# A change to a kernel

A Trainium2 kernel in raw Bass. Each change is traced through the code before it is run; then its result is given, and at the end why.

## The inputs

From the reference program:

~~~python
D_MODEL = 1024
BATCH = 1
SEQ = 256
DEPTH = 2
CHUNK = 64
Q_BLOCK = 128
HEAD_DIM = 64
RMS_EPS = 1e-6
A_HEADS = 4
A_V_DIM = 2 * HEAD_DIM
B_HEADS = 8
IDX_HEADS = 4
IDX_DIM = HEAD_DIM
TOPK_MAX = 256
C_HEADS = D_MODEL // HEAD_DIM
C_LEFT_CHUNKS = 8
C_BAND = (C_LEFT_CHUNKS + 1) * CHUNK
C_REL_CLIP = 128
T5_BUCKETS = 32
T5_MAX_DIST = 1024
T5_HEADS = A_HEADS + B_HEADS
N_GROUPS = 4
EXPERTS_PER_GROUP = 8
N_EXPERTS = N_GROUPS * EXPERTS_PER_GROUP
EXPERT_TOPK = 2
D_EXPERT = D_MODEL // 2
N_EVEN = (DEPTH + 1) // 2
N_ODD = DEPTH // 2
AB_WIDTHS = (A_HEADS * 2 * HEAD_DIM, A_HEADS * 2 * HEAD_DIM, A_HEADS * A_V_DIM,
             B_HEADS * HEAD_DIM, HEAD_DIM, HEAD_DIM, IDX_HEADS * IDX_DIM, IDX_DIM, IDX_HEADS)
AB_SPLITS = tuple(sum(AB_WIDTHS[:i + 1]) for i in range(len(AB_WIDTHS) - 1))
AB_IN = sum(AB_WIDTHS)
AB_OUT = A_HEADS * A_V_DIM + B_HEADS * HEAD_DIM
NEG = -1e30
kernel_name = "hybrid_chunk_causal_diff_dsa_band_hmoe"
def setup_inputs(seed: int = 0) -> dict:
    key = jax.random.key(seed)
    ks = jax.random.split(key, 20)
    f32 = jnp.float32
    def nrm(k, shape, fan_in):
        return jax.random.normal(k, shape, f32) * (fan_in ** -0.5)
    def gain(k, shape):
        return 1.0 + 0.02 * jax.random.normal(k, shape, f32)
    return {
        "x": jax.random.normal(ks[0], (BATCH, SEQ, D_MODEL), f32),
        "t5_bias": 0.2 * jax.random.normal(ks[1], (T5_BUCKETS, T5_HEADS), f32),
        "ln_mix": gain(ks[2], (DEPTH, D_MODEL)),
        "ln_ffn": gain(ks[3], (DEPTH, D_MODEL)),
        "ln_final": gain(ks[4], (D_MODEL,)),
        "ab_w_in": nrm(ks[5], (N_EVEN, D_MODEL, AB_IN), D_MODEL),
        "ab_w_out": nrm(ks[6], (N_EVEN, AB_OUT, D_MODEL), AB_OUT),
        "diff_lambda": 0.1 * jax.random.normal(ks[7], (N_EVEN, 4, HEAD_DIM), f32),
        "diff_subln": gain(ks[8], (N_EVEN, A_V_DIM)),
        "c_w_in": nrm(ks[9], (N_ODD, D_MODEL, 3 * C_HEADS * HEAD_DIM), D_MODEL),
        "c_w_out": nrm(ks[10], (N_ODD, C_HEADS * HEAD_DIM, D_MODEL), C_HEADS * HEAD_DIM),
        "c_rel_bias": 0.2 * jax.random.normal(ks[11], (N_ODD, 2 * C_REL_CLIP + 1, C_HEADS), f32),
        "moe_w_rg": nrm(ks[12], (DEPTH, D_MODEL, N_GROUPS), D_MODEL),
        "moe_b_rg": 0.01 * jax.random.normal(ks[13], (DEPTH, N_GROUPS), f32),
        "moe_w_re": nrm(ks[14], (DEPTH, D_MODEL, N_EXPERTS), D_MODEL),
        "moe_b_re": 0.01 * jax.random.normal(ks[15], (DEPTH, N_EXPERTS), f32),
        "moe_w_gate": nrm(ks[16], (DEPTH, N_EXPERTS, D_MODEL, D_EXPERT), D_MODEL),
        "moe_w_up": nrm(ks[17], (DEPTH, N_EXPERTS, D_MODEL, D_EXPERT), D_MODEL),
        "moe_w_down": nrm(ks[18], (DEPTH, N_EXPERTS, D_EXPERT, D_MODEL), D_EXPERT),
    }
def setup_inputs(seed=0):
    import zlib
    import numpy as np
    out = dict(_drawn_inputs(seed))
    spreads = {}
    factors = {'ln_final': 2.867, 'moe_b_rg': 7.136, 'moe_b_re': 2.922}
    for name, (base, spread) in spreads.items():
        noise = np.random.default_rng([zlib.crc32(name.encode()), seed]).standard_normal(out[name].shape)
        drawn = base * np.exp(spread * noise) if base else spread * noise
        out[name] = __import__('jax').numpy.asarray(drawn.astype(out[name].dtype))
    for name, factor in factors.items():
        out[name] = (out[name] * factor).astype(out[name].dtype)
    return out
~~~

## The kernel

This version passes the check below. Parts that the changes do not touch are left out, as marked.

~~~python
from contextlib import ExitStack
import numpy as np
import concourse.bass as bass
from concourse import mybir
FP32 = mybir.dt.float32
INT32 = mybir.dt.int32
ALU = mybir.AluOpType
ACT = mybir.ActivationFunctionType
AX = mybir.AxisListType
P = 128
SEQ, D, DEPTH = 256, 1024, 2
NT = SEQ // P
NK = D // P
CHUNK = 64
EPS = 1e-6
A_HEADS, B_HEADS, C_HEADS, IDX_HEADS, HD = 4, 8, 16, 4, 64
A_V = 2 * HD
# ... lines 18 to 23 left out
GROUPS, PER_GROUP, TOP_EXPERTS = 4, 8, 2
EXPERTS = GROUPS * PER_GROUP
F = D // 2
NF = F // P
ROUTES = GROUPS + EXPERTS
CW = 256
# ... lines 30 to 35 left out
OUT_CHUNKS = D * NK // SLOT_W
KPC = NK // OUT_CHUNKS
AT_ONCE = 2
SLOTS = P // AT_ONCE
PAIRS = EXPERTS // AT_ONCE
MAX_PASSES = SEQ // SLOTS
PEELED = 2
LAST = 3
PICKED = SEQ * TOP_EXPERTS
UP_CHUNKS = 4
# ... lines 46 to 48 left out
BW = BL + 1
PICKS = NT * AT_ONCE
UNITS = 16
ATT = 3
# ... lines 53 to 80 left out
ORDER = ([8, 9, 6, 7, 0, 2, 4, 1, 3, 5], [8, 0, 4, 1, 5, 9, 2, 6, 10, 3, 7, 11])
# ... lines 82 to 91 left out
    for pos, c in enumerate(ORDER[layer]):
# ... lines 93 to 103 left out
                out.append(("step", step, None))
                step += 1
    return out + [("step", n, None) for n in range(step, UNITS + FLUSH)]
# ... lines 107 to 114 stand in the diff
def by_dve(layer, pos):
    return ORDER[layer][pos] in BY_DVE[layer]
def copies(layer, pos):
    return sum(by_dve(layer, n) == by_dve(layer, pos) for n in range(pos + 1))
def build(nc, x, t5, ln_mix, ln_ffn, ln_final, ab_in, ab_out, lam, subln, c_in, c_out, rel,
          w_rg, b_rg, w_re, b_re, w_gate, w_up, w_down, consts, hot_t5, hot_rel, out):
    ctx = ExitStack()
    with ctx:
# ... lines 123 to 126 left out
        def per_layer(name):
            return [sem(f"{name}{l}") for l in range(DEPTH)]
# ... lines 129 to 131 left out
        acts = sb("acts", [P, 2 * NT * D + 4 * P + SEQ])
        bias = sb("bias", [P, C_HEADS, SEQ])
        mix = sb("mix", [P, 6144])
# ... lines 135 to 137 left out
        drop0 = sb("drop0", [P, P])
        sm = sb("sm", [P, 128])
        more_passes = sb("more_passes", [1, 1], INT32)
        PS = ctx.enter_context(nc.psum_tensor("PS", [P, 8, 512], FP32))
        bounce = nc.dram_tensor("bounce", [DEPTH, C_HEADS, BW], FP32, kind="Internal")
        wo = places[:, CHUNKS:PLACES, :].rearrange("p c (k n) -> p c k n", n=D)
# ... lines 144 to 150 stand in the diff
        flip = kon[:, P:2 * P]
        before = kon[:, 2 * P:3 * P]
        ones = kon[:, 3 * P:4 * P]
        def at(base, *shape):
            n = int(np.prod(shape))
            ap = mix[:, base:base + n]
            if len(shape) == 2:
                ap = ap.rearrange("p (a b) -> p a b", b=shape[1])
            if len(shape) == 3:
                ap = ap.rearrange("p (a b c) -> p a b c", b=shape[1], c=shape[2])
            return ap
# ... lines 162 to 165 left out
        vB = at(5120, NT, HD)
        wI = at(5248, NT, IDX_HEADS)
        sublnb = at(5256, A_V)
# ... lines 169 to 194 stand in the diff
        pT = gain.rearrange("p (a n) -> p a n", a=2)
        raw = bias[:, :, :].rearrange("p a n -> p (a n)")
# ... lines 197 to 232 left out
        s_gain, s_ss, s_ms, s_rs, s_xn = sem("gain_in"), sem("squares"), sem("mean_sq"), sem("rstd"), sem("normed")
        s_turn, s_td, s_ta = sem("turned"), sem("turned_dve"), sem("turned_act")
# ... lines 235 to 246 left out
        s_lg, s_rd, s_re, s_ch, s_rk = (sem("route_logits"), sem("route_diff"), sem("route_exp"), sem("chosen"), sem("ranked"))
        s_go = per_layer("routed")
        s_used = per_layer("chunks_used")
        s_now, s_pk, s_pw = per_layer("columns_copied"), sem("picked"), per_layer("pick_weighted")
        s_wt, s_base = sem("weights_known"), sem("bases_known")
        s_g, s_xa, s_xd = sem("gathered"), sem("gathered_act"), sem("gathered_dve")
        s_xg, s_pkt, s_pkT = per_layer("xg_ready"), per_layer("pick_turned"), per_layer("pickT_ready")
# ... lines 254 to 257 left out
        s_lT, s_lc = sem("route_products"), sem("route_copied")
# ... lines 259 to 268 left out
        def _(sp):
# ... lines 270 to 292 left out
            def chunk(l, pair, i, c):
                n = once(i, c)
                signal = s_place[l][place_of(i, c)] if n is None else s_once[n]
                src, j = block_of(c)
                if n == 0:
                    w = SLOT_W // AT_ONCE
                    for e in range(AT_ONCE):
                        sp.dma_start(slot(i, c, e), src[l, pair, j // 2, :, j % 2, e * w:(e + 1) * w]).then_inc(signal, 16)
                    return
                sp.dma_start(whole(i, c), src[l, bass.ds(pair, 1), j // 2, :, j % 2].rearrange("o p n -> p (o n)")).then_inc(signal, 16)
# ... lines 303 to 307 left out
            for l in range(DEPTH):
# ... lines 309 to 324 left out
                for c in range(OUT_CHUNKS):
                    if l:
                        sp.wait_ge(s_used[0], trips * CHUNKS - left_at(CHUNKS + c))
                    w_out(l, c)
                for c in range(CHUNKS):
                    if c < IN_CHUNKS[l]:
                        sp.wait_ge(s_proj[l], c + 1)
# ... lines 332 to 334 left out
                sp.wait_ge(s_lo, UNITS * l + UNITS)
                if l == 0:
                    sp.wait_ge(s_ssa, 3 * 4)
                for c in range(OUT_CHUNKS + 1, OUT_CHUNKS + 1 + IN_BIAS):
                    chunk(l, 1, 1, c)
# ... lines 340 to 346 stand in the diff
                for c in range(OUT_CHUNKS + ONCE, CHUNKS):
                    sp.wait_ge(s_used[l], used_before(1, c))
                    chunk(l, 1, 1, c)
                for i in range(2, ROUND):
                    if l == 0 and i == 3:
                        sp.wait_ge(s_used[0], CHUNKS + OUT_CHUNKS + 1 + IN_BIAS)
                        sp.dma_start(bias[:, :, :], raw_rows(1, C_HEADS)).then_inc(s_z[1], 16)
                    for c in range(0, CHUNKS, 2):
                        sp.wait_ge(s_used[l], used_before(i, c + 1))
                        two_chunks(l, i, i, c)
                sp.wait_ge(s_go[l], 1)
                trips = sp.snap(sp.value_load(more_passes[0:1, 0:1], min_val=0, max_val=MAX_PASSES - 1) * PAIRS + PAIRS)
                with sp.Fori(0, trips // ROUND - 1) as g:
                    for i in range(ROUND, 2 * ROUND):
                        for c in range(0, CHUNKS, 2):
                            sp.wait_ge(s_used[l], g * (ROUND * CHUNKS) + used_before(i, c + 1))
# ... lines 363 to 369 stand in the diff
        def _(pool):
            pool.memset(half, -0.5).then_inc(s_half, 1)
            def rstd_of(n, t):
                pool.wait_ge(s_ss, 2 * n + t + 1)
                pool.tensor_scalar(rstd[:, t:t + 1], ss[:, t:t + 1], 1.0 / D, EPS, ALU.mult, ALU.add).then_inc(s_ms, 1)
# ... lines 375 to 381 left out
            for l in range(DEPTH):
                if l == 0:
                    for n in range(4):
                        cols = slice(2 * n, 2 * n + 2)
# ... lines 386 to 396 left out
                def pick_rows(i, first=False):
# ... lines 398 to 407 left out
                    for t in range(NT):
                        for e in range(AT_ONCE):
                            pool.tensor_scalar(pickw[:, t, e * SLOTS:(e + 1) * SLOTS], now_slots, now[:, t, e:e + 1],
                                               now_w[:, t, e:e + 1], ALU.is_equal, ALU.mult).then_inc(s_pw[l], 1)
# ... lines 412 to 415 left out
                pool.wait_ge(s_go[l], 1)
# ... lines 417 to 422 left out
            for t in range(NT):
                rstd_of(2 * DEPTH, t)
        @block.scalar
        def _(act):
# ... lines 427 to 433 stand in the diff
            def turn_copy(j, t):
                act.wait_ge(s_turn, 4 * j + 2 * t + 2)
                act.activation(xT[:, 4:8, t * P:(t + 1) * P], PS[:, 2 * t + 1].rearrange("p (k n) -> p k n", k=4), ACT.Copy)\
                    .then_inc(s_ta, 1)
# ... lines 438 to 441 left out
            def exps(l, u):
                act.wait_ge(s_lo, UNITS * l + u + 1)
                n = unit_of(l, u)[3]
                for j in range(2):
                    act.activation(att[:, u % ATT, j, 0:n], att[:, u % ATT, j, 0:n], ACT.Exp, bias=nmax[:, u % ATT, j:j + 1],
                                   accum_out=den[:, 2 * u + j:2 * u + j + 1]).then_inc(s_ex, 1)
# ... lines 448 to 480 left out
            def mixer(l):
                for what, n, _ in events(l):
# ... lines 483 to 489 left out
                        spread_copy()
                    elif what == "index":
# ... lines 492 to 498 stand in the diff
                            exps(l, n)
                        if output_due(n) and unit_of(l, n - FLUSH)[0] == "a":
# ... lines 501 to 504 left out
            act.dma_start(kon[:, :], consts).then_inc(s_kon, 16)
# ... lines 506 to 515 left out
            act.activation(rows_rel, PS[0:C_HEADS, 5, 0:BW], ACT.Copy).then_inc(s_vecsb, 1)
            act.wait_ge(s_lred, 2)
            act.activation(lsum[:, 2:4], lsum[:, 0:2], ACT.Exp).then_inc(s_lexp, 1)
            for l in range(DEPTH):
# ... lines 520 to 525 left out
                if l == 0:
                    for t in range(NT):
# ... lines 528 to 579 stand in the diff
                load_gain(2 * l + 2)
                act.wait_ge(s_go[l], 1)
                more = act.value_load(more_passes[0:1, 0:1], min_val=0, max_val=MAX_PASSES - 1)
# ... lines 583 to 594 left out
        def _(dve):
            chain = [0]
            def link(ins):
                chain[0] += 1
                ins.then_inc(s_dve, 1)
                dve.wait_ge(s_dve, chain[0])
# ... lines 601 to 608 left out
            def turn_copy(j, t):
                dve.wait_ge(s_turn, 4 * j + 2 * t + 1)
                dve.tensor_copy(xT[:, 0:4, t * P:(t + 1) * P], PS[:, 2 * t].rearrange("p (k n) -> p k n", k=4)).then_inc(s_td, 1)
# ... lines 612 to 701 left out
            def gained(l, t, b):
                dve.wait_ge(s_h, 4 * l + 2 * t + b + 1)
                if t == 0 and b == 0:
# ... lines 705 to 711 stand in the diff
                dve.wait_ge(s_rs, 2 * (2 * l + 1) + t + 1)
                dve.tensor_scalar(xn[:, t], xn[:, t], rstd[:, t:t + 1], None, ALU.mult)
            rsm_view = lambda o, n: rsm[:, o:o + NT * n].rearrange("p (t n) -> p t n", n=n)
            group, upg = rsm_view(48, GROUPS), rsm_view(56, GROUPS)
            es, sel, t8 = rsm_view(64, PER_GROUP), rsm_view(80, PER_GROUP), rsm_view(96, 8)
# ... lines 717 to 722 stand in the diff
                return group[:, t].unsqueeze(2).broadcast_to((P, GROUPS, PER_GROUP))
            def route(l, t):
                def col(a):
                    return a[:, t:t + 1]
                dve.wait_ge(s_lg, NT * l + t + 1)
                if t == 0:
                    dve.wait_ge(s_br, 16 * 4)
                link(dve.scalar_tensor_tensor(lg[:, t], PS[:, 6 + t, P:P + ROUTES], rstd[:, t:t + 1], br[:, l], ALU.mult, ALU.add))
                link(dve.tensor_reduce(col(gm), lg[:, t, 0:GROUPS], AX.X, ALU.max))
                dve.tensor_scalar(rd_g[:, t], lg[:, t, 0:GROUPS], col(gm), None, ALU.subtract).then_inc(s_rd, 1)
                link(dve.tensor_scalar(group[:, t], lg[:, t, 0:GROUPS], col(gm), None, ALU.is_equal))
                link(dve.tensor_tensor_scan(upg[:, t], group[:, t], group[:, t], 0.0, ALU.add, ALU.max))
                link(dve.scalar_tensor_tensor(group[:, t], upg[:, t], 1.0, group[:, t], ALU.is_le, ALU.mult))
                g4 = by_expert(t)
                link(dve.tensor_tensor(ge(prod[:, t]), ge(lg[:, t, GROUPS:ROUTES]), g4, ALU.mult))
                link(dve.tensor_reduce(es[:, t], prod[:, t].rearrange("p (g e) -> p e g", g=GROUPS), AX.X, ALU.add))
                link(dve.max(t8[:, t], es[:, t]))
                dve.tensor_scalar(rd_e[:, t], es[:, t], t8[:, t, 0:1], None, ALU.subtract).then_inc(s_rd, 1)
                dve.tensor_scalar(sam[:, t], es[:, t], t8[:, t, 1:2], None, ALU.is_equal)
                link(dve.tensor_scalar(mor[:, t], es[:, t], t8[:, t, 1:2], 0.0, ALU.is_gt, ALU.add, accum_out=col(cnt)))
                link(dve.tensor_tensor_scan(upe[:, t], sam[:, t], sam[:, t], 0.0, ALU.add, ALU.max))
# ... lines 744 to 751 stand in the diff
                ee = re_e[:, t]
                dve.wait_ge(s_re, 2 * NT * l + 2 * t + 1)
                link(dve.tensor_reduce(col(gs), re_g[:, t], AX.X, ALU.add))
                dve.wait_ge(s_re, 2 * NT * l + 2 * t + 2)
                link(dve.tensor_tensor(ee, ee, sel[:, t], ALU.mult))
                link(dve.tensor_reduce(col(es1), ee, AX.X, ALU.add))
                link(dve.tensor_tensor(col(fac), col(es1), col(gs), ALU.mult))
                link(dve.reciprocal(col(fac), col(fac)))
                link(dve.tensor_scalar(ee, ee, col(fac), None, ALU.mult))
                ins = dve.tensor_tensor(ge(comb[:, t]), by_expert(t), ee.unsqueeze(1).broadcast_to((P, GROUPS, PER_GROUP)), ALU.mult)
                if known is None:
# ... lines 763 to 804 stand in the diff
            dve.wait_ge(s_vec, 1)
            dve.tensor_copy(rows_t5, PS[0:A_HEADS + B_HEADS, 4, 0:BW]).then_inc(s_vecsb, 1)
            dve.wait_ge(s_lamin, 32)
            for j in range(2):
                link(dve.tensor_tensor(lamb[:, 2 * j], lamb[:, 2 * j], lamb[:, 2 * j + 1], ALU.mult))
                dve.tensor_reduce(lsum[:, j:j + 1], lamb[:, 2 * j], AX.X, ALU.add).then_inc(s_lred, 1)
# ... lines 811 to 814 left out
            for l in range(DEPTH):
# ... lines 816 to 820 left out
                if l == 0:
                    for t in range(NT):
                        dve.wait_ge(s_turn, 4 + 2 * t + 1)
# ... lines 824 to 826 left out
                gained(l, 0, 0)
                residual(l, 1)
# ... lines 829 to 846 stand in the diff
                    dve.tensor_tensor(hid, PS[:, 3], hid, ALU.mult).then_inc(s_hi[l], 1)
                    dve.wait_ge(s_pkt[l], i + 1)
                    dve.tensor_copy(pickT, PS[:, 3, 0:NT * P].rearrange("p (t n) -> p t n", t=NT)).then_inc(s_pkT[l], 1)
                    dve.wait_ge(s_used[l], i * CHUNKS + CHUNKS)
                    dve.tensor_copy(ye[:, 512:1024], PS[:, 7]).then_inc(s_yd[l], 1)
                experts(0)
                experts(1)
                dve.wait_ge(s_go[l], 1)
# ... lines 855 to 862 left out
                for q in range(4):
                    t, cols = q // 2, slice(512 * (q % 2), 512 * (q % 2) + 512)
                    dve.wait_ge(s_sca[l], q + 1)
                    dve.tensor_tensor(h[:, t, cols], PS[:, Y_BANK[q]], h[:, t, cols], ALU.add).then_inc(s_add[l], 1)
                dve.wait_ge(s_add[l], 4)
            for t in range(NT):
                for b in range(2):
                    scaled(2 * DEPTH, t, slice(512 * b, 512 * b + 512))
        @block.tensor
# ... lines 872 to 882 stand in the diff
                pe.wait_ge(s_ta, turns[0] + t - 1)
            def turn_bias(l, b, bank):
                mm(PS[:, bank], flip, bias[:, 2 * b:2 * b + 2, :], start=True, stop=True).then_inc(s_flip[l], 1)
            def copied(l, c):
                pos = ORDER[l].index(c)
                pe.wait_ge((s_pd if by_dve(l, pos) else s_pa)[l], copies(l, pos))
            def project_tile(l, pos, quarter):
                half, ks = quarter // 2, range(quarter % 2 * NK // 2, (quarter % 2 + 1) * NK // 2)
                c = ORDER[l][pos]
                w = place(pos).rearrange("p (k n) -> p k n", n=CW)
                bank = PS[:, 6 + pos % 2]
                if quarter == 0:
                    pe.wait_ge(s_place[l][pos], 16)
                    if pos >= 2:
                        copied(l, ORDER[l][pos - 2])
                if c not in (4, 5) if l == 0 else c < 8:
                    m = min(P, IN_WIDTH[l] - c * CW - half * P)
                    for k in ks:
                        last = mm(bank[0:m, half * SEQ:(half + 1) * SEQ], w[:, k, half * P:half * P + m], xT[:, k, :],
# ... lines 902 to 964 left out
            def values(l, u):
# ... lines 966 to 975 left out
                if kind == "a":
                    copied(0, 4 + i // 2)
                    for kt in range(n // P):
                        last = mm(PS[:, 4 + qt, i % 2 * A_V:(i % 2 + 1) * A_V], pT[:, u % 2, kt * P:(kt + 1) * P],
                                  vA[:, kt, i * A_V:(i + 1) * A_V], start=(kt == 0), stop=(kt == n // P - 1))
                else:
# ... lines 982 to 985 left out
                    for kt in range(n // P):
                        for j in range(2):
                            hd, o = 2 * i + j, (j * (n // P) + kt) * P
                            last = mm(PS[j * HD:(j + 1) * HD, 4 + u % 2, 0:P],
                                      vB[:, kt] if kind == "b" else vC[:, kt, hd * HD:(hd + 1) * HD],
                                      pT[:, u % 2, o:o + P], start=(kt == 0), stop=(kt == n // P - 1))
                last.then_inc(s_pv, 1)
            def out_part(l, q, part, signal=False):
                t, b = q // 2, q % 2
                for m in part:
                    k = OUT_ORDER[l][m]
                    if q == 0:
                        pe.wait_ge(s_place[l][CHUNKS + k // KPC], 16)
                    if l:
                        src = qkC[:, k]
                    else:
                        src = qB[:, k - 4] if k >= 4 else xT[:, k]
                    last = mm(PS[:, OUT_BANK[q]], src[:, t * P:(t + 1) * P], wo[:, k // KPC, k % KPC, 512 * b:512 * b + 512],
                              start=(m == 0), stop=(m == NK - 1))
                    if q == 3 and m % KPC == KPC - 1:
                        last.then_inc(s_od[l], 1)
                    elif m == NK - 1:
                        last.then_inc(s_od[l], 1)
            def early_out(l, n):
                q, part = n // 2, range(n % 2 * EARLY // 2, (n % 2 + 1) * EARLY // 2)
# ... lines 1011 to 1022 left out
            def mixer(l):
                for what, n, quarter in events(l):
# ... lines 1025 to 1040 left out
                    elif what == "step":
# ... lines 1042 to 1045 left out
                        elif n - UNITS < EARLY:
                            early_out(l, n - UNITS)
                        if 2 <= n <= UNITS + 1:
# ... lines 1049 to 1099 stand in the diff
                    w = [slot(n, c, e).rearrange("p (k n) -> p k n", k=KPU) for e in range(AT_ONCE)]
# ... lines 1101 to 1107 stand in the diff
                    chunk_there(n, 2 * UP_CHUNKS + k, rounds)
                    w = [slot(n, 2 * UP_CHUNKS + k, e) for e in range(AT_ONCE)]
                    for b in range(2):
                        for e in range(AT_ONCE):
                            last = mm(PS[e * SLOTS:(e + 1) * SLOTS, 6 + b, :], hidT[:, k, e * SLOTS:(e + 1) * SLOTS],
                                      w[e][:, 512 * b:512 * b + 512], start=(k == 0), stop=(k == NF - 1))
                    last.then_inc(s_used[l], 1)
                def scatter(q, first=False, final=False):
                    t, b = q // 2, q % 2
                    last = mm(PS[:, Y_BANK[q]], pickT[:, t], ye[:, 512 * b:512 * b + 512], start=first, stop=final)
                    if final:
                        last.then_inc(s_sca[l], 1)
# ... lines 1120 to 1123 left out
                def pair(i, n, rounds=0, first=False, second=False):
# ... lines 1125 to 1131 left out
                    for k in range(NF):
                        last = nc.tensor.transpose(PS[:, 2, k * P:(k + 1) * P], hid[:, k * P:(k + 1) * P], ident)
                    last.then_inc(s_ht[l], 1)
# ... lines 1135 to 1138 left out
                    for t in range(NT):
                        last = nc.tensor.transpose(PS[:, 3, t * P:(t + 1) * P], pickw[:, t], ident)
                    last.then_inc(s_pkt[l], 1)
# ... lines 1142 to 1149 stand in the diff
                    pair(n, n)
                pe.wait_ge(s_go[l], 1)
                more = pe.value_load(more_passes[0:1, 0:1], min_val=0, max_val=MAX_PASSES - 1)
# ... lines 1153 to 1166 left out
                ye_there(rounds * ROUND + 2 * ROUND - 1)
                for q in range(4):
                    scatter(q, final=True)
# ... lines 1170 to 1176 stand in the diff
                mixer(l)
                late = range(EARLY, NK)
# ... lines 1179 to 1189 left out
                if l == 0:
                    turned()
# ... lines 1192 to 1209 stand in the diff
def shape_constants():
    import math
# ... lines 1212 to 1259 left out
~~~

## The check

Each version is built for the chip and then run in the instruction-level simulator with its race detector on. The run must end, and the outputs must be finite and agree with the reference within bounds. A version can fail by a data race, a semaphore race, a deadlock, NaN or inf, wrong values, a read of memory that it has not written, or a refusal by the build. The simulator fills memory that was never written with NaN and refuses most reads of bytes that still belong to an earlier tile. The race detector takes semaphore waits and drains, with what follows from them, as order. Queue order serves between TensorE's matmuls and transposes, except in the row-tile case below; on another engine it does not order a compute instruction's write after an earlier compute instruction's read, whatever the distance. It also counts as data races, when nothing orders them, two engines on one PSUM bank and 32-partition quadrant, reads included; two matmuls from different row tiles of one tiling mode into one bank and quadrant; and two Pool instructions in which different Q7 cores both read or both write the same 16 partitions, the cores being counted from each operand's start partition. A wait on an engine's compute instruction covers its earlier compute instructions. Most reads of SBUF or PSUM bytes last written under another tensor's name are refused, padding included.

## Change 1, to the kernel above

~~~diff
--- before.py
+++ after.py
@@ -107,8 +107,11 @@
 OUT_ORDER = ([4, 5, 6, 7, 0, 1, 2, 3], [0, 1, 2, 3, 4, 5, 6, 7])
 EARLY = 4
 OUT_BANK = (6, 7, 4, 5)
-GATHER_BANK = (0, 1, 2, 3, 6, 7, 0, 1)
-BLOCK = (4, 5, 6, 7, 0, 2, 1, 3)
+GATHER_BANK = ((0, 1, 2, 3), (5, 6, 7, 4))
+PER_BANK = 2
+AREA = SLOTS * (AT_ONCE + 1)
+COPIES = AT_ONCE * NT
+FIRST_COPIES = NK // PER_BANK * COPIES
 Y_BANK = (0, 1, 4, 5)
 def output_due(n):
     return n >= FLUSH and (n - FLUSH) % 2 == 1
@@ -144,7 +147,7 @@
         xn = acts[:, 0:NT * D].rearrange("p (t n) -> p t n", t=NT)
         xT = acts[:, NT * D:2 * NT * D].rearrange("p (k n) -> p k n", k=NK)
         kon = acts[:, 2 * NT * D:2 * NT * D + 4 * P + SEQ]
-        xg_all = acts[:, 0:NK * PICKED].rearrange("p (b n) -> p b n", b=NK)
+        sorted_x = [acts[:, NT * D:2 * NT * D], acts[:, 0:NT * D]]
         gain = gain_att[:, 0:D]
         att = gain_att[:, D:].rearrange("p (u a n) -> p u a n", u=ATT, a=2)
         ident = kon[:, 0:P]
@@ -169,26 +172,27 @@
         lamb = at(5384, 4, HD)
         qkC = at(0, 16, SEQ)
         vC = at(4096, NT, D)
-        xg = at(0, NK, P)
-        hid = at(1024, F)
+        xg = at(0, NK, AREA)
+        ye = at(2560, D)
+        pick = at(2560, NT, SEQ)
+        logT = at(2560 + SEQ, NT, P)
+        known = at(3072, NT, 2 * EXPERTS + 1)
+        pickw = at(3584, NT, AT_ONCE * SLOTS)
+        pickT = at(3840, NT, P)
+        rank = at(4096, NT, EXPERTS)
+        comb = at(4160, NT, EXPERTS)
+        tables = at(4224, 3, MAX_PASSES * EXPERTS).bitcast(INT32)
+        hid = at(4608, F)
         hidT = gain_att[:, SLOT_W:SLOT_W + F].rearrange("p (a b) -> p a b", a=NF)
-        ye = at(2560, D)
-        logT = at(2560, NT, P)
-        pick_all = at(2560, NT, PICKED)
-        pickw = at(3840, NT, AT_ONCE * SLOTS)
-        pickT = at(4096, NT, P)
-        rank = at(4352, NT, EXPERTS)
-        comb = at(4416, NT, EXPERTS)
-        chose = at(4480, NT, EXPERTS)
-        lg = at(4544, NT, ROUTES)
-        prod = at(4616, NT, EXPERTS)
-        rsm = at(4680, 256)
+        lg = at(4608, NT, ROUTES)
+        prod = at(4680, NT, EXPERTS)
+        rsm = at(4744, 192)
+        chose_before = at(4936, NT, 2 * EXPERTS + 1)
+        late, both, early = (at(5066 + 2 * j, NT) for j in range(3))
         rd_g, re_g, rd_e, re_e = (rsm[:, o:o + NT * n].rearrange("p (t n) -> p t n", t=NT)
                                   for o, n in ((0, GROUPS), (8, GROUPS), (16, PER_GROUP), (32, PER_GROUP)))
-        now, now_w, now_slots = at(4936, NT, AT_ONCE), at(4940, NT, AT_ONCE), at(4944, SLOTS)
-        pos, counts, starts = at(3584, NT, EXPERTS), at(3648, EXPERTS), at(3680, EXPERTS)
-        bases_f, bases = at(3712, MAX_PASSES * EXPERTS), drop0[0:1, :].bitcast(INT32)
-        late, both, early, early2 = (at(5008 + 2 * j, NT) for j in range(4))
+        now, now_w = (drop0[:, o:o + NT * AT_ONCE].rearrange("p (t n) -> p t n", t=NT) for o in (0, 4))
+        now_slots = drop0[:, 8:8 + SLOTS]
         isc, cand, over, same = (bias[:, 12 + j] for j in range(4))
         sqa = bias[:, 12:16]
         drop = [drop0[:, :], over]
@@ -340,7 +344,7 @@
                 for m in range(OUT_CHUNKS):
                     sp.wait_ge(s_od[l], 3 + m + 1)
                     chunk(l, 1, 1, OUT_ORDER[l][m * KPC] // KPC)
-                sp.wait_ge(s_xn, 4 * l + 4)
+                sp.wait_ge(s_xn, 5 * l + 5)
                 chunk(l, 1, 1, OUT_CHUNKS + 1 + IN_BIAS)
                 sp.wait_ge(s_ss, 2 * (2 * l + 1) + 2)
                 chunk(l, 1, 1, OUT_CHUNKS)
@@ -363,7 +367,7 @@
                             two_chunks(l, (g * ROUND + i) % PAIRS, i, c)
             for q in range(2 * NT):
                 t, cols = q // 2, slice(q % 2 * D // 2, (q % 2 + 1) * D // 2)
-                sp.wait_ge(s_xn, 2 * 4 + q + 1)
+                sp.wait_ge(s_xn, DEPTH * 5 + q + 1)
                 sp.dma_start(out[0, t * P:(t + 1) * P, cols], xn[:, t, cols]).then_inc(s_final, 16)
             sp.wait_ge(s_final, 16 * 2 * NT)
         @block.gpsimd
@@ -427,7 +431,7 @@
             gains = [ln_mix[0:1], ln_ffn[0:1], ln_mix[1:2], ln_ffn[1:2], ln_final.rearrange("(a d) -> a d", a=1)]
             def load_gain(n):
                 if n:
-                    act.wait_ge(s_xn, 2 * n)
+                    act.wait_ge(s_xn, 5 * (n // 2) + 2 * (n % 2))
                 act.dma_start(gain, gains[n].broadcast_to((P, D))).then_inc(s_gain, 16)
             def squares(n, t, junk):
                 act.activation(junk, h[:, t], ACT.Square, accum_out=ss[:, t:t + 1]).then_inc(s_ss, 1)
@@ -492,7 +496,7 @@
                         index_relu(n)
                     elif what == "step":
                         if n == 0:
-                            act.wait_ge(s_xn, 4 * l + 2)
+                            act.wait_ge(s_xn, 5 * l + 2)
                         if 2 <= n <= UNITS + 1:
                             probs_copy(l, n - 2)
                         if n < UNITS:
@@ -528,52 +532,58 @@
                         act.wait_ge(s_turn, 4 + 2 * t + 2)
                         act.activation(xT[:, 2:4, t * P:(t + 1) * P], PS[:, 2 * t + 1, 0:2 * P].rearrange("p (k n) -> p k n", k=2),
                                        ACT.Copy).then_inc(s_ta, 1)
+                def exps_of(t):
+                    for j, (a, b) in enumerate(((rd_g, re_g), (rd_e, re_e))):
+                        act.wait_ge(s_rd, 2 * NT * l + 2 * t + j + 1)
+                        act.activation(b[:, t], a[:, t], ACT.Exp).then_inc(s_re, 1)
                 for t in range(NT):
                     act.wait_ge(s_h, 4 * l + 2 * t + 2)
                     squares(2 * l + 1, t, mix[:, (4 + t) * D:(5 + t) * D])
                     turn_copy(2 * l + 2, t)
                     act.wait_ge(s_lT, NT * l + t + 1)
                     act.activation(logT[0:ROUTES, t], PS[0:ROUTES, 6 + t, 0:P], ACT.Copy).then_inc(s_lc, 1)
-                    for j, (a, b) in enumerate(((rd_g, re_g), (rd_e, re_e))):
-                        act.wait_ge(s_rd, 2 * NT * l + 2 * t + j + 1)
-                        act.activation(b[:, t], a[:, t], ACT.Exp).then_inc(s_re, 1)
-                def gathered_copy(k):
-                    act.wait_ge(s_g, NK * l + (NK if k >= 6 else k + 1))
-                    act.activation(xg_all[:, BLOCK[k]], PS[:, GATHER_BANK[k]], ACT.Copy).then_inc(s_xa, 1)
-                def base_of(i, e):
-                    return act.value_load(bases[0:1, bass.ds(i * AT_ONCE + e, 1)], min_val=0, max_val=PICKED)
-                def window(base, e, blocks=slice(0, NK)):
-                    src = acts[:, bass.ds(base, NK * PICKED)].rearrange("p (b n) -> p b n", b=NK)
-                    act.activation(xg[:, blocks, e * SLOTS:(e + 1) * SLOTS], src[:, blocks, 0:SLOTS], ACT.Copy).then_inc(s_xg[l], 1)
+                    if t == 0:
+                        exps_of(0)
+                def gathered_copy(b):
+                    act.wait_ge(s_g, NK * l + b + 1)
+                    act.activation(sorted_x[0][:, b * 512:(b + 1) * 512], PS[:, GATHER_BANK[0][b]], ACT.Copy).then_inc(s_xa, 1)
+                def entries_of(i, e):
+                    return [act.value_load(tables[0:1, j, bass.ds(i * AT_ONCE + e, 1)], min_val=0, max_val=(SEQ, SLOTS, SEQ)[j])
+                            for j in range(3)]
+                def ranges(entries, ready, blocks=slice(0, NK), first_of_all=False):
+                    for e in range(AT_ONCE):
+                        first, to, second = entries[e]
+                        for t, start, at_col in ((0, first, e * SLOTS), (1, second, to + e * SLOTS)):
+                            src = acts[:, bass.ds(start + (NT * D if t == 0 else 0), NK * SEQ)].rearrange("p (b n) -> p b n", b=NK)
+                            dst = mix[:, bass.ds(at_col, NK * AREA)].rearrange("p (b n) -> p b n", b=NK)
+                            if not (first_of_all and e == t == 0):
+                                act.wait_ge(s_xg[l], ready + 2 * e + t)
+                            act.activation(dst[:, blocks, 0:SLOTS], src[:, blocks, 0:SLOTS], ACT.Copy).then_inc(s_xg[l], 1)
                 def experts(i, first=False, final=False):
                     if not final:
-                        base = [base_of(i + 1, e) for e in range(AT_ONCE)]
+                        entries = [entries_of(i + 1, e) for e in range(AT_ONCE)]
                     act.wait_ge(s_used[l], i * CHUNKS + UP_CHUNKS)
                     if not first:
                         act.wait_ge(s_ht[l], i)
                     act.activation(hid, PS[:, 2], ACT.Silu).then_inc(s_si[l], 1)
                     if not final:
                         act.wait_ge(s_used[l], i * CHUNKS + 2 * UP_CHUNKS)
-                        for e in range(AT_ONCE):
-                            window(base[e], e)
+                        ranges(entries, i * COPIES + FIRST_COPIES)
                     act.wait_ge(s_ht[l], i + 1)
                     act.activation(hidT, PS[:, 2].rearrange("p (k n) -> p k n", k=NF), ACT.Copy).then_inc(s_hT[l], 1)
                     act.wait_ge(s_used[l], i * CHUNKS + CHUNKS)
                     act.activation(ye[:, 0:512], PS[:, 6], ACT.Copy).then_inc(s_ya[l], 1)
-                gathered_copy(0)
-                gathered_copy(2)
-                act.wait_ge(s_base, l + 1)
-                base = [base_of(0, e) for e in range(AT_ONCE)]
-                act.wait_ge(s_xa, 4 * l + 2)
-                act.wait_ge(s_xd, 4 * l + 2)
-                for e in range(AT_ONCE):
-                    window(base[e], e, slice(4, 8))
-                gathered_copy(4)
-                gathered_copy(6)
-                act.wait_ge(s_xa, 4 * l + 4)
-                act.wait_ge(s_xd, 4 * l + 4)
-                for e in range(AT_ONCE):
-                    window(base[e], e, slice(0, 4))
+                for b in range(NK // PER_BANK):
+                    gathered_copy(b)
+                exps_of(1)
+                act.wait_ge(s_base, 2 * l + 2)
+                entries = [entries_of(0, e) for e in range(AT_ONCE)]
+                for b in range(NK // PER_BANK):
+                    act.wait_ge(s_xd, NK // PER_BANK * l + b + 1)
+                    if b == 0:
+                        act.wait_ge(s_xa, NK // PER_BANK * (l + 1))
+                    ranges(entries, b * COPIES, slice(b * PER_BANK, (b + 1) * PER_BANK), b == 0)
+                act.wait_ge(s_go[l], 1)
                 experts(0, first=True)
                 experts(1)
                 act.wait_ge(s_used[l], CHUNKS + OUT_CHUNKS + ONCE)
@@ -705,7 +715,7 @@
                     dve.wait_ge(s_gain, 16 * (2 * l + 2))
                 cols = slice(512 * b, 512 * b + 512)
                 ins = dve.tensor_tensor(xn[:, t, cols], h[:, t, cols], gain[:, cols], ALU.mult)
-                if b:
+                if b or t:
                     ins.then_inc(s_xn, 1)
             def rescaled(l, t):
                 dve.wait_ge(s_turn, 4 * (2 * l + 2) + 2 * t + 2)
@@ -717,6 +727,8 @@
             mor, sam, upe = rsm_view(112, PER_GROUP), rsm_view(128, PER_GROUP), rsm_view(144, PER_GROUP)
             gm, gs, em, es1, cnt, fac = (rsm[:, 160 + 2 * j:162 + 2 * j] for j in range(6))
             mxc, stp = rsm[:, 180:181], rsm[:, 184:188]
+            chose = chose_before[:, :, 0:EXPERTS]
+            total = prod[:, 0]
             def ge(a):
                 return a.rearrange("p (g e) -> p g e", g=GROUPS)
             def by_expert(t):
@@ -744,8 +756,9 @@
                 link(dve.tensor_scalar(upe[:, t], upe[:, t], col(cnt), float(TOP_EXPERTS), ALU.add, ALU.is_le))
                 link(dve.tensor_tensor(sam[:, t], upe[:, t], sam[:, t], ALU.mult))
                 link(dve.tensor_tensor(sel[:, t], sam[:, t], mor[:, t], ALU.add))
-                dve.tensor_tensor(ge(chose[:, t]), g4, sel[:, t].unsqueeze(1).broadcast_to((P, GROUPS, PER_GROUP)),
-                                  ALU.mult).then_inc(s_ch, 1)
+                link(dve.tensor_tensor(ge(chose[:, t]), g4, sel[:, t].unsqueeze(1).broadcast_to((P, GROUPS, PER_GROUP)), ALU.mult))
+                dve.tensor_tensor_scan(chose_before[:, t, EXPERTS + 1:2 * EXPERTS + 1], chose[:, t], chose[:, t], 0.0,
+                                       ALU.add, ALU.max).then_inc(s_ch, 1)
             def weights(l, t, known=None):
                 def col(a):
                     return a[:, t:t + 1]
@@ -763,42 +776,54 @@
                     link(ins)
                 else:
                     ins.then_inc(known, 1)
+            def picks(l, t):
+                dve.wait_ge(s_rk, 2 * NT * l + 2 * t + 1)
+                link(dve.scalar_tensor_tensor(prod[:, t], PS[:, 4, t * P:t * P + EXPERTS], 1.0, chose[:, t], ALU.add, ALU.mult,
+                                              accum_out=both[:, t:t + 1]))
+                link(dve.tensor_reduce(late[:, t:t + 1], prod[:, t], AX.X, ALU.max))
+                link(dve.tensor_tensor(early[:, t:t + 1], both[:, t:t + 1], late[:, t:t + 1], ALU.subtract))
+                iota = kon[:, 4 * P:4 * P + SEQ]
+                link(dve.tensor_scalar(pick[:, t], iota, late[:, t:t + 1], None, ALU.is_equal))
+                dve.scalar_tensor_tensor(pick[:, t], iota, early[:, t:t + 1], pick[:, t], ALU.is_equal, ALU.add).then_inc(s_pk, 1)
+            def entries(l):
+                dve.wait_ge(s_rk, 2 * NT * (l + 1))
+                dve.tensor_copy(known, PS[:, 4, 0:NT * P].rearrange("p (t n) -> p t n", t=NT)[:, :, EXPERTS:3 * EXPERTS + 1])\
+                    .then_inc(s_base, 1)
+                dve.wait_ge(s_base, 2 * l + 1)
+                dve.tensor_copy(tables[0:1, 0, 0:EXPERTS], known[0:1, 0, EXPERTS:2 * EXPERTS])
+                dve.tensor_scalar(tables[0:1, 1, 0:EXPERTS], known[0:1, 0, 0:EXPERTS], float(SLOTS), None, ALU.min)
+                dve.tensor_copy(tables[0:1, 2, 0:EXPERTS], known[0:1, 1, EXPERTS:2 * EXPERTS]).then_inc(s_base, 1)
+            def later_entries():
+                for j in range(1, MAX_PASSES):
+                    cols = slice(j * EXPERTS, (j + 1) * EXPERTS)
+                    part = prod[0:1, 1]
+                    dve.tensor_scalar(tables[0:1, 0, cols], known[0:1, 0, EXPERTS:2 * EXPERTS], float(SLOTS * j), float(SEQ),
+                                      ALU.add, ALU.min)
+                    link(dve.tensor_scalar(part, known[0:1, 0, 0:EXPERTS], -float(SLOTS * j), 0.0, ALU.add, ALU.max))
+                    link(dve.tensor_scalar(tables[0:1, 1, cols], part, float(SLOTS), None, ALU.min))
+                    link(dve.tensor_scalar(part, known[0:1, 0, 0:EXPERTS], -1.0, float(SLOTS * j), ALU.mult, ALU.add))
+                    link(dve.scalar_tensor_tensor(part, part, 0.0, known[0:1, 1, EXPERTS:2 * EXPERTS], ALU.max, ALU.add))
+                    link(dve.tensor_scalar(tables[0:1, 2, cols], part, float(SEQ), None, ALU.min))
             def ranks(l):
-                dve.wait_ge(s_ch, NT * l + 2)
-                dve.wait_ge(s_rk, 2 * l + 1)
-                link(dve.scalar_tensor_tensor(rank, PS[:, 4, 0:NT * EXPERTS].rearrange("p (t n) -> p t n", t=NT), 1.0, chose,
-                                              ALU.add, ALU.mult))
-                dve.wait_ge(s_rk, 2 * l + 2)
-                link(dve.tensor_copy(counts, PS[:, 5, 0:EXPERTS]))
-                link(dve.tensor_tensor_scan(starts, counts, counts, 0.0, ALU.add, ALU.max))
-                link(dve.tensor_tensor(starts, starts, counts, ALU.subtract))
-                link(dve.tensor_tensor(pos, chose, starts.unsqueeze(1).broadcast_to((P, NT, EXPERTS)), ALU.mult))
-                link(dve.tensor_tensor(pos, pos, rank, ALU.add))
-                link(dve.tensor_reduce(late, pos, AX.X, ALU.max))
-                link(dve.tensor_reduce(both, pos, AX.X, ALU.add))
-                link(dve.tensor_tensor(early, both, late, ALU.subtract))
-                link(dve.tensor_scalar(early2, early, -float(SEQ), None, ALU.add))
-                iota = kon[:, 4 * P:4 * P + SEQ]
                 for t in range(NT):
-                    a, b = pick_all[:, t, 0:SEQ], pick_all[:, t, SEQ:2 * SEQ]
-                    dve.tensor_scalar(a, iota, late[:, t:t + 1], None, ALU.is_equal)
-                    link(dve.tensor_scalar(b, iota, float(SEQ), late[:, t:t + 1], ALU.add, ALU.is_equal))
-                    dve.scalar_tensor_tensor(a, iota, early[:, t:t + 1], a, ALU.is_equal, ALU.add).then_inc(s_pk, 1)
-                    dve.scalar_tensor_tensor(b, iota, early2[:, t:t + 1], b, ALU.is_equal, ALU.add).then_inc(s_pk, 1)
-                for j in range(MAX_PASSES):
-                    ins = dve.tensor_scalar(bases_f[0:1, j * EXPERTS:(j + 1) * EXPERTS], starts[0:1], float(SLOTS * j), float(PICKED),
-                                            ALU.add, ALU.min)
-                link(ins)
-                dve.tensor_copy(bases, bases_f[0:1]).then_inc(s_base, 1)
+                    if t == 0:
+                        link(dve.tensor_tensor(rank[:, 0], known[:, 0, EXPERTS:2 * EXPERTS], chose[:, 0], ALU.mult))
+                    else:
+                        link(dve.tensor_tensor(rank[:, 1], known[:, 1, EXPERTS:2 * EXPERTS], known[:, 0, 0:EXPERTS], ALU.subtract))
+                        link(dve.tensor_tensor(rank[:, 1], rank[:, 1], chose[:, 1], ALU.mult))
+                    link(dve.tensor_tensor(rank[:, t], prod[:, t], rank[:, t], ALU.subtract))
+                weights(l, 0)
                 weights(l, 1, s_wt)
-                link(dve.tensor_reduce(mxc, counts, AX.X, ALU.max))
+                link(dve.tensor_tensor(total, known[:, 0, 0:EXPERTS], known[:, 1, 0:EXPERTS], ALU.add))
+                link(dve.tensor_reduce(mxc, total, AX.X, ALU.max))
                 for j in range(1, MAX_PASSES):
                     link(dve.tensor_scalar(stp[:, j:j + 1], mxc, float(SLOTS * j), None, ALU.is_gt))
                 link(dve.tensor_reduce(stp[:, 0:1], stp[:, 1:MAX_PASSES], AX.X, ALU.add))
+                later_entries()
                 dve.tensor_copy(more_passes[:, :], stp[0:1, 0:1]).then_inc(s_go[l], 1)
-            def gathered_copy(l, k):
-                dve.wait_ge(s_g, NK * l + (NK if k >= 6 else k + 1))
-                dve.tensor_copy(xg_all[:, BLOCK[k]], PS[:, GATHER_BANK[k]]).then_inc(s_xd, 1)
+            def gathered_copy(l, b):
+                dve.wait_ge(s_g, NK * l + NK // PER_BANK + b + 1)
+                dve.tensor_copy(sorted_x[1][:, b * 512:(b + 1) * 512], PS[:, GATHER_BANK[1][b]]).then_inc(s_xd, 1)
             norm(0)
             for t in range(NT):
                 turn_copy(0, t)
@@ -829,18 +854,21 @@
                 gained(l, 0, 1)
                 residual(l, 2)
                 turn_copy(2 * l + 2, 0)
+                gained(l, 1, 0)
                 rescaled(l, 0)
-                gained(l, 1, 0)
+                link(dve.memset(chose_before[:, :, EXPERTS:EXPERTS + 1], 0.0))
                 route(l, 0)
-                weights(l, 0)
+                turn_copy(2 * l + 2, 1)
                 residual(l, 3)
                 gained(l, 1, 1)
-                turn_copy(2 * l + 2, 1)
+                picks(l, 0)
                 rescaled(l, 1)
                 route(l, 1)
+                picks(l, 1)
+                entries(l)
+                for b in range(NK // PER_BANK):
+                    gathered_copy(l, b)
                 ranks(l)
-                for k in range(1, NK, 2):
-                    gathered_copy(l, k)
                 def experts(i):
                     dve.wait_ge(s_used[l], i * CHUNKS + 2 * UP_CHUNKS)
                     dve.wait_ge(s_si[l], i + 1)
@@ -872,11 +900,13 @@
         def _(pe):
             mm = nc.tensor.matmul
             turns = [0]
+            def half_turn(t, b):
+                for kk in range(4):
+                    last = nc.tensor.transpose(PS[:, 2 * t + b, kk * P:(kk + 1) * P], xn[:, t, (4 * b + kk) * P:(4 * b + kk + 1) * P], ident)
+                last.then_inc(s_turn, 1)
             def turn(t):
                 for b in range(2):
-                    for kk in range(4):
-                        last = nc.tensor.transpose(PS[:, 2 * t + b, kk * P:(kk + 1) * P], xn[:, t, (4 * b + kk) * P:(4 * b + kk + 1) * P], ident)
-                    last.then_inc(s_turn, 1)
+                    half_turn(t, b)
                 turns[0] += 1
             def turned(t=1):
                 pe.wait_ge(s_td, turns[0] + t - 1)
@@ -1049,51 +1079,49 @@
                             turn_probs(l, n - 2)
                         if 3 <= n <= UNITS + 2:
                             values(l, n - 3)
-            def route(l, t):
+            def route(l, t, ks=range(NK)):
                 if t == 0:
                     pe.wait_ge(s_wr[l], 32)
-                for k in range(NK):
+                for k in ks:
                     if k == 0:
                         pe.wait_ge(s_td, turns[0])
                     if k == NK // 2:
                         pe.wait_ge(s_ta, turns[0])
                     last = mm(PS[0:ROUTES, 6 + t, 0:P], wr[:, k, :], xT[:, k, t * P:(t + 1) * P], start=(k == 0), stop=(k == NK - 1))
-                last.then_inc(s_lT, 1)
+                if NK - 1 in ks:
+                    last.then_inc(s_lT, 1)
             def route_back(l, t):
                 pe.wait_ge(s_lc, NT * l + t + 1)
                 nc.tensor.transpose(PS[:, 6 + t, P:P + ROUTES], logT[0:ROUTES, t], ident[0:ROUTES, 0:ROUTES]).then_inc(s_lg, 1)
-            def ranks(l):
-                pe.wait_ge(s_ch, NT * l + 1)
-                mm(PS[:, 4, 0:EXPERTS], before, chose[:, 0], start=True, stop=True)
-                mm(PS[:, 4, EXPERTS:2 * EXPERTS], ones, chose[:, 0], start=True, stop=False)
-                mm(PS[:, 5, 0:EXPERTS], ones, chose[:, 0], start=True, stop=False)
-                pe.wait_ge(s_ch, NT * l + 2)
-                mm(PS[:, 4, EXPERTS:2 * EXPERTS], before, chose[:, 1], start=False, stop=True).then_inc(s_rk, 1)
-                mm(PS[:, 5, 0:EXPERTS], ones, chose[:, 1], start=False, stop=True).then_inc(s_rk, 1)
+            def ranks(l, t):
+                pe.wait_ge(s_ch, NT * l + t + 1)
+                o = t * P
+                mm(PS[:, 4, o:o + EXPERTS], before, chose_before[:, t, 0:EXPERTS], start=True, stop=False)
+                mm(PS[:, 4, o:o + EXPERTS], ones, chose_before[:, t, EXPERTS:2 * EXPERTS], start=False, stop=True).then_inc(s_rk, 1)
+                mm(PS[:, 4, o + EXPERTS:o + 3 * EXPERTS + 1], ones, chose_before[:, t], start=True, stop=True).then_inc(s_rk, 1)
+            def gather(l, t):
+                pe.wait_ge(s_pk, NT * l + t + 1)
+                for b, bank in enumerate(GATHER_BANK[t]):
+                    if bank == 4:
+                        pe.wait_ge(s_base, 2 * l + 1)
+                    for kk in range(PER_BANK):
+                        k = b * PER_BANK + kk
+                        last = mm(PS[:, bank, kk * SEQ:(kk + 1) * SEQ], xn[:, t, k * P:(k + 1) * P], pick[:, t], start=True, stop=True)
+                    last.then_inc(s_g, 1)
             def experts(l):
                 def chunk_there(n, c, rounds):
                     if once(n, c) is not None:
                         pe.wait_ge(s_once[once(n, c)], (AT_ONCE if once(n, c) == 0 else 1) * 16 * (l + 1))
                     else:
                         pe.wait_ge(s_place[l][signal_of(n, c)], rounds * (16 * (ROUND * CHUNKS // PLACES)) + 16 * loads(l, n, c))
-                def gather(k):
-                    if k >= 6:
-                        pe.wait_ge((s_xa, s_xd)[k % 2], 4 * l + 1)
-                    for t in range(NT):
-                        if k == 0:
-                            pe.wait_ge(s_pk, 4 * l + 2 * t + 2)
-                        last = mm(PS[:, GATHER_BANK[k]], xn[:, t, k * P:(k + 1) * P], pick_all[:, t], start=(t == 0), stop=(t == NT - 1))
-                    last.then_inc(s_g, 1)
                 def up_chunk(i, first, n, rounds, c):
                     part = c // UP_CHUNKS
                     if first and c == 0:
-                        pe.wait_ge(s_xa, 4 * l + 2)
-                        pe.wait_ge(s_xd, 4 * l + 2)
-                        pe.wait_ge(s_xg[l], AT_ONCE)
-                    if first and c == 2:
-                        pe.wait_ge(s_xg[l], 2 * AT_ONCE)
+                        pe.wait_ge(s_xa, NK // PER_BANK * (l + 1))
+                    if first and c < UP_CHUNKS:
+                        pe.wait_ge(s_xg[l], (c + 1) * COPIES)
                     if not first and c == 0:
-                        pe.wait_ge(s_xg[l], i * AT_ONCE + 2 * AT_ONCE)
+                        pe.wait_ge(s_xg[l], i * COPIES + FIRST_COPIES)
                     if not first and c == UP_CHUNKS:
                         pe.wait_ge(s_pkT[l], i)
                     chunk_there(n, c, rounds)
@@ -1101,7 +1129,7 @@
                     for kk in range(KPU):
                         k = c % UP_CHUNKS * KPU + kk
                         for e in range(AT_ONCE):
-                            last = mm(PS[e * SLOTS:(e + 1) * SLOTS, 2 + part, :], xg[:, BLOCK[k], e * SLOTS:(e + 1) * SLOTS],
+                            last = mm(PS[e * SLOTS:(e + 1) * SLOTS, 2 + part, :], xg[:, k, e * SLOTS:(e + 1) * SLOTS],
                                       w[e][:, kk, :], start=(k == 0), stop=(k == NK - 1))
                     last.then_inc(s_used[l], 1)
                 def down_chunk(n, rounds, k):
@@ -1142,8 +1170,6 @@
                     pe.wait_ge(s_hT[l], i + 1)
                     for k in range(NF):
                         down_chunk(n, rounds, k)
-                for k in range(NK):
-                    gather(k)
                 pair(0, 0, first=True)
                 pair(1, 1, second=True)
                 for n in range(2, ROUND):
@@ -1170,7 +1196,7 @@
             pe.wait_ge(s_kon, 16)
             for l in range(DEPTH):
                 for t in range(NT):
-                    pe.wait_ge(s_xn, 4 * l + t + 1)
+                    pe.wait_ge(s_xn, 5 * l + t + 1)
                     turn(t)
                 if l == 0:
                     turned()
@@ -1192,18 +1218,26 @@
                 else:
                     pe.wait_ge(s_out[l], UNITS)
                 out_part(l, 2, range(NK))
-                pe.wait_ge(s_xn, 4 * l + 3)
+                pe.wait_ge(s_xn, 5 * l + 3)
                 turn(0)
                 out_part(l, 3, [0])
                 route(l, 0)
                 out_part(l, 3, [1])
                 route_back(l, 0)
-                out_part(l, 3, range(2, NK))
-                pe.wait_ge(s_xn, 4 * l + 4)
-                turn(1)
-                route(l, 1)
+                out_part(l, 3, [2, 3])
+                pe.wait_ge(s_xn, 5 * l + 4)
+                half_turn(1, 0)
+                out_part(l, 3, range(4, NK))
+                turns[0] += 1
+                route(l, 1, range(NK // 2))
+                pe.wait_ge(s_xn, 5 * l + 5)
+                half_turn(1, 1)
+                ranks(l, 0)
+                route(l, 1, range(NK // 2, NK))
                 route_back(l, 1)
-                ranks(l)
+                gather(l, 0)
+                ranks(l, 1)
+                gather(l, 1)
                 experts(l)
 _INS = ["x", "t5_bias", "ln_mix", "ln_ffn", "ln_final", "ab_w_in", "ab_w_out", "diff_lambda", "diff_subln", "c_w_in",
         "c_w_out", "c_rel_bias", "moe_w_rg", "moe_b_rg", "moe_w_re", "moe_b_re", "moe_w_gate", "moe_w_up", "moe_w_down"]
~~~

### Trace

1. The hunks, in order.
 - Constants: `GATHER_BANK` becomes two rows, `(0,1,2,3)` and `(5,6,7,4)`. `AREA` = 64*3 = 192, `COPIES` = 4, `FIRST_COPIES` = 16.
 - Views: `sorted_x` lies over the `xT` and `xn` parts of `acts`. `mix` gets new offsets or sizes for `xg`, `pick`, `known`, `tables`, `chose_before` and others. `now*` moves to `drop0`.
 - SP: `s_xn` thresholds go from 4 to 5 per layer.
 - Activation queue: `load_gain`, `exps_of`, `gathered_copy`, `entries_of`, `ranges`; semaphores `s_xa`, `s_xd`, `s_xg`, `s_base`.
 - DVE: `gained` signals for `b or t`; `route` writes `chose_before`; new `picks`, `entries`, `later_entries`; `ranks` rewritten; the order of calls changes.
 - PE: `half_turn`, a split `route`, `ranks(l, t)` all in bank 4, `gather(l, t)`, new `s_xg` thresholds, and a new tail order.

2. `mix` layout, in fp32 columns.
 - `xg` 0..1536, `ye` and `pick` from 2560 (512 for `pick`, to 3072), `logT` 2816..3072, `known` 3072..3202, `pickw` 3584..3840, `pickT` 3840..4096.
 - `rank` 4096..4160, `comb` 4160..4224, `tables` 3*128 → 4224..4608, `hid` 4608..5120.
 - `lg` 4608..4680, `prod` 4680..4744, `rsm` 4744..4936, `chose_before` 4936..5066, `late`, `both` and `early` 5066..5072.
 - MAX_PASSES = 256/64 = 4, so a table row holds 128 entries.
 - `logT` shares `pick[:, 1]`. PE reads `logT` for t = 1 in `route_back(l, 1)`, whose `s_lg` DVE takes in `route(l, 1)` before `picks(l, 1)`. `pick[:, 0]` is 2560..2816, clear of it.
 - `hid` covers `lg`, `prod`, `rsm` and part of `chose_before`. The added `act.wait_ge(s_go[l], 1)` before `experts(0, first=True)` places the first `hid` write after all of DVE's `ranks`. This closes.

3. Dynamic ranges: do the copies stay inside their tensors?
 - Source: start at most 256, plus 2048, plus length 2048 = 4352, against `acts` width 2048*2+768 = 4864.
 - Destination: `to + e*SLOTS` ≤ 128, and 128+7*192+64 = 1536, the end of `xg`.
 - Expert 0's second range can cover columns 64..127. Expert 1's first range rewrites them later, ordered by `act.wait_ge(s_xg[l], ready + 2 * e + t)`.
 - Can a window reach the next block while DVE still fills it? For pair 0 the starts are 0 and count0 ≤ 128, and 128+64 = 192 < 256, so none spills during the block-by-block copies. Later pairs run after all four `s_xd` waits.

4. `s_xn`: `gained` signals (0,1), (1,0) and (1,1), three, plus two from `norm`, giving 5 per layer. `turn(0)` at 5l+3, `half_turn(1, 0)` at 5l+4, `half_turn(1, 1)` at 5l+5. `load_gain(1)` waits 2, (2) waits 5, (4) waits 10. `DEPTH*5+q+1` starts at 11. The counts agree.

5. Does overwriting `xn` with `sorted_x[1]` damage the gather? `gather(l, 1)` reads `xn[:, 1, k*P:...]`, `acts` columns 1024..2047.
 - DVE copies b = 0, 1 write 0..1023, which only `gather(l, 0)` read, and that precedes `s_g` 8l+5.
 - b = 2 writes 1024..1535, k = 0..3, read by groups 0 and 1; its wait is 8l+7.
 - b = 3 writes k = 4..7; its wait is 8l+8.
 - `s_g` rises 4+4 = 8 = NK per layer. Closed.

6. Values of rank and start. `chose_before` holds 32 choices, a zero, and 32 running sums, so columns 32..63 are exclusive sums. The zero column is written by `dve.memset(chose_before[:, :, EXPERTS:EXPERTS + 1], 0.0)`. The 65-column product fills o+32..o+96, and `known` takes exactly 65 columns. Columns o..o+31 hold earlier tokens plus starts, both counted within tile t, with 1 added in `picks`, a 1-based position that is matched against `iota`. The formulas hold.

7. `ranks(l, t)` and `picks(l, t)` on PSUM bank 4. PE issues three matmuls:
 - `mm(PS[:, 4, o:o + EXPERTS], before, ...)` with no increment;
 - `mm(PS[:, 4, o:o + EXPERTS], ones, ... stop=True).then_inc(s_rk, 1)`;
 - `mm(PS[:, 4, o + EXPERTS:o + 3 * EXPERTS + 1], ones, ...).then_inc(s_rk, 1)`.
 For l = 0, t = 0 the second matmul takes `s_rk` to 1 and the third to 2. DVE has `dve.wait_ge(s_rk, 2 * NT * l + 2 * t + 1)`, that is 1, and then reads `PS[:, 4, t * P:t * P + EXPERTS]`. So DVE is released by the second matmul, while the third still has to write columns 32..96 of the same bank, on all 128 partitions.

8. Does anything else order the third matmul before that read?
 - PE's instructions before it are `half_turn(1, 1)` and the `s_ch` wait, neither of which follows from `picks`.
 - DVE's waits before `picks` (`turn_copy(2 * l + 2, 1)`, `residual(l, 3)`, `gained(l, 1, 1)`) concern work that PE issues before `ranks(l, 0)`.
 - A wait covers instructions earlier than the signalling one; the third matmul is later.
 - In the other direction, the matmul does not wait for the read: its last wait is `s_ch`, signalled in `route(l, 0)`, before `picks(l, 0)`.
 - For t = 1 the threshold is 3 and the third matmul gives 4: the same pattern. In layer 1 the thresholds are 5 and 7, against 6 and 8.

9. Do disjoint columns save it? The Trainium skill's PSUM page states that a TensorE write and a VectorE read in one bank and 32-partition quadrant collide even at disjoint columns, and tells authors to guard by bank × quadrant. The check counts this as a data race too. The removed code kept the two signals in separate banks: `s_rk` 2l+1 released bank 4, while the next product went to `PS[:, 5, 0:EXPERTS]`. Putting both into bank 4 while keeping the early wait leaves the pair unordered.

10. Remaining places.
 - `ranks(l, 1)` against `picks(l, 0)`: PE waits `s_ch` 2l+2, signalled in `route(l, 1)`, after `picks(l, 0)` on DVE; ordered.
 - `gather(l, 1)` into bank 4 waits `s_base` 2l+1, which follows the copy of `known`; ordered.
 - Banks 0..3 in `gather(l, 0)`: the turn copies were already awaited by `route(l, 1, ...)` through `s_td` and `s_ta`.
 - Deadlock: the ScalarE queue does `exps_of(1)` after its four gather copies, and DVE needs `s_re` only in `ranks`, after its own gather copies. No cycle shows.

11. Forecast. Data flow, counts and most orderings hold. The one fault met is the DVE read of bank 4 released by the second rank matmul while the third writes that bank, for both tiles of both layers. No semaphore orders the pair, so an ordering-based detector should report it in layer 0, at `picks(0, 0)`, before any output is compared.

Verdict before the run: it fails with a data race (chance of passing: 6 in 100).

### Result

The version failed with a data race.

~~~text
RaceCondition: Single-core race (core 0)
WRITE(acts) without proper synchronization with prior op READ(acts) which is PE instruction #361, but this WRITE is only synchronized with PE instructions through #360.
Prior Instruction I-4945 :  PE Matmult out=[dt.float32@PS_set+2560:[[4096, 128], [1, 512]]] in=[dt.float32@places_set+25088:[[32768, 128], [1, 512]], dt.float32@acts_set+2176:[[4864, 128], [1, 128]]] start_tensor_calc=False stop_tensor_calc=False tile_size=(128, 128) tile_position=(0, 0) 
Current Instruction I-3634 : DVE TensorCopy wait:S[turned]>=11 out=[dt.float32@acts_set+2176:[[4864, 128], [256, 4], [1, 128]]] in=[dt.float32@PS_set+1024:[[4096, 128], [1, 512]]]  update:S[turned_dve]++1
~~~

## Trying a fix

PE #361 reads `acts` from 2176, which is `xT[:, 0]` columns 128..255, and writes bank 5 (`PS`+2560). That is `out_part(0, 3, ...)` at m = 4, k = 0, where `src = xT[:, k]`. The DVE writer is `turn_copy(2, 1)`, waiting `turned` >= 4*2+2+1 = 11. The change puts `half_turn(1, 0)`, which gives 11, before `out_part(l, 3, range(4, NK))`, so layer 0's copy may overwrite `xT[:, 0:4]` while four products still read it. Layer 1 reads `qkC`. The repair must put those reads before the signal; delaying the DVE wait would also serve, but reordering PE needs no new count. Steps 7 to 9 hold too: `picks` accepts `s_rk` from the second rank product while the third writes bank 4, for both tiles, so its wait goes up by one.

~~~diff
--- before.py
+++ after.py
@@ -778,5 +778,5 @@
                     ins.then_inc(known, 1)
             def picks(l, t):
-                dve.wait_ge(s_rk, 2 * NT * l + 2 * t + 1)
+                dve.wait_ge(s_rk, 2 * NT * l + 2 * t + 2)
                 link(dve.scalar_tensor_tensor(prod[:, t], PS[:, 4, t * P:t * P + EXPERTS], 1.0, chose[:, t], ALU.add, ALU.mult,
                                               accum_out=both[:, t:t + 1]))
@@ -1225,8 +1225,7 @@
                 out_part(l, 3, [1])
                 route_back(l, 0)
-                out_part(l, 3, [2, 3])
+                out_part(l, 3, range(2, NK))
                 pe.wait_ge(s_xn, 5 * l + 4)
                 half_turn(1, 0)
-                out_part(l, 3, range(4, NK))
                 turns[0] += 1
                 route(l, 1, range(NK // 2))
~~~

The increment to 11 now follows every `xT` read of the output product, and the `s_rk` values 2, 4, 6 and 8 cover all three rank products of each tile. No count changes. The output product waits for nothing that DVE does after its copy, and PE issues the third rank product without waiting for `picks`, so no cycle arises. The remaining risk is a fault hidden further on, in the moved `mix` views, `drop0`, or the left-out Pool and DVE lines. Chance of passing: 73 in 100.

The patched version passed the check.

The run confirms that the fault is gone and no other shows in the simulator; the patched version was not run on a chip. The reorder cures it. It gives up starting `half_turn(1, 0)` ahead of the last four output products, in layer 1 too, where they read `qkC` and need no such order; the split of the turn and of `route` stays. The raised `s_rk` wait was never run alone, so it is unproven.

## Why change 1 failed

The rule comes from the check: a wait covers only instructions up to the signalling one, so nothing held the copy back from reads that PE issues later. The old kernel was protected because it finished `out_part(l, 3, range(2, NK))` before `turn(1)`. A chip could be harmed too, since by the code DVE may overwrite a matmul operand that is not yet read.

The trace in hindsight. Right outcome, wrong cause: no step tested `out_part` against the `xT` overwrite. Steps 7 to 9 decided the forecast on another pair, two instructions in bank 4.

Step 11, "The one fault met is the DVE read of bank 4", is false as a forecast of the report: the detector named a matmul read of `xT` and `turn_copy`, which comes before `picks(0, 0)`. Step 2, "part of `chose_before`", is false: `hid` 4608..5120 contains all of 4936..5066.

The bank 4 fault looks real by the code, but no run reports it. The patched version does not have it: its DVE wait takes in the 65-column product.

Step 4's two signals from `norm` rest on left-out lines.

To carry over. When an instruction and its signal are moved ahead of other work in the same queue, check which buffer each remaining instruction reads or writes, through any index table, against what the engine released by the signal reads or overwrites.
